# A change to a kernel

A Trainium2 kernel in raw Bass. Each change is traced through the code before it is run; then its result is given, and at the end why.

## The inputs

From the reference program:

~~~python
D_MODEL = 1024
BATCH = 1
SEQ = 256
DEPTH = 2
DEC_BATCH = 8
DEC_SEQ = 8
PAST_LEN = 2048
PAGE_SIZE = 128
D_MIX = 2 * D_MODEL
HG_WIDTH = D_MIX // 2
HG_KDIM = 128
HG_HEADS = HG_WIDTH // HG_KDIM
HG_VDIM = HG_WIDTH // HG_HEADS
HG_CHUNK = 32
LB_FLOOR = 1e-30
M_DINNER = D_MIX - HG_WIDTH
M_HEADDIM = 64
M_HEADS = M_DINNER // M_HEADDIM
M_DSTATE = 128
M_GROUPS = 2
CONV_W = 4
CONV_DIM = M_DINNER + 2 * M_GROUPS * M_DSTATE
M_CHUNK = 64
DT_MIN = 0.001
DT_MAX = 0.1
D_FF = 2816
EPS = 1e-6
PROJ_SIZES = (HG_HEADS * HG_KDIM, HG_HEADS * HG_KDIM, HG_HEADS * HG_VDIM, HG_HEADS * HG_VDIM, M_DINNER, CONV_DIM, M_HEADS)
D_PROJ = sum(PROJ_SIZES)
PROJ_SPLITS = tuple(int(s) for s in np.cumsum(PROJ_SIZES)[:-1])
kernel_name = "hymba_hgrn2_mamba2_macaron_step"
_drawn_inputs = setup_inputs
def setup_inputs(seed: int = 0) -> dict:
    key = jax.random.key(seed)
    ks = jax.random.split(key, 24)
    f32 = jnp.float32
    def nrm(k, shape, fan):
        return jax.random.normal(k, shape, f32) * (fan ** -0.5)
    def gauss(k, shape, s=1.0):
        return jax.random.normal(k, shape, f32) * s
    dt = jnp.exp(jax.random.uniform(ks[9], (DEPTH, M_HEADS), f32) * (math.log(DT_MAX) - math.log(DT_MIN)) + math.log(DT_MIN))
    return {
        "x_prompt": gauss(ks[0], (BATCH, SEQ, D_MODEL)),
        "x_sample": gauss(ks[1], (DEC_BATCH, DEC_SEQ, D_MODEL)),
        "state_hgrn": gauss(ks[2], (DEPTH, DEC_BATCH, HG_HEADS, HG_KDIM, HG_VDIM), 0.5),
        "state_ssm": gauss(ks[3], (DEPTH, DEC_BATCH, M_HEADS, M_HEADDIM, M_DSTATE), 0.5),
        "state_conv": gauss(ks[4], (DEPTH, DEC_BATCH, CONV_W - 1, CONV_DIM)),
        "w_in": nrm(ks[5], (DEPTH, D_MODEL, D_PROJ), D_MODEL),
        "hg_lb_logits": gauss(ks[6], (DEPTH, HG_HEADS * HG_KDIM)),
        "conv_w": nrm(ks[7], (DEPTH, CONV_W, CONV_DIM), CONV_W),
        "conv_b": gauss(ks[8], (DEPTH, CONV_DIM), 0.02),
        "dt_bias": dt + jnp.log(-jnp.expm1(-dt)),
        "a_log": jnp.log(jax.random.uniform(ks[10], (DEPTH, M_HEADS), f32, minval=1.0, maxval=16.0)),
        "d_skip": 1.0 + gauss(ks[11], (DEPTH, M_HEADS), 0.1),
        "hg_norm_w": 1.0 + gauss(ks[12], (DEPTH, HG_WIDTH), 0.05),
        "ssm_norm_w": 1.0 + gauss(ks[13], (DEPTH, M_DINNER), 0.05),
        "w_out": nrm(ks[14], (DEPTH, D_MIX, D_MODEL), D_MIX),
        "ffn1_w_gate": nrm(ks[15], (DEPTH, D_MODEL, D_FF), D_MODEL),
        "ffn1_w_up": nrm(ks[16], (DEPTH, D_MODEL, D_FF), D_MODEL),
        "ffn1_w_down": nrm(ks[17], (DEPTH, D_FF, D_MODEL), D_FF),
        "ffn2_w_gate": nrm(ks[18], (DEPTH, D_MODEL, D_FF), D_MODEL),
        "ffn2_w_up": nrm(ks[19], (DEPTH, D_MODEL, D_FF), D_MODEL),
        "ffn2_w_down": nrm(ks[20], (DEPTH, D_FF, D_MODEL), D_FF),
        "norm_gain": 1.0 + gauss(ks[21], (DEPTH, 6, D_MODEL), 0.05),
    }
def setup_inputs(seed=0):
    import zlib
    import numpy as np
    out = dict(_drawn_inputs(seed))
    spreads = {}
    factors = {}
    for name, (base, spread) in spreads.items():
        noise = np.random.default_rng([zlib.crc32(name.encode()), seed]).standard_normal(out[name].shape)
        drawn = base * np.exp(spread * noise) if base else spread * noise
        out[name] = __import__('jax').numpy.asarray(drawn.astype(out[name].dtype))
    for name, factor in factors.items():
        out[name] = (out[name] * factor).astype(out[name].dtype)
    return out
~~~

## The kernel

This version passes the check below. Parts that the changes do not touch are left out, as marked.

~~~python
from contextlib import ExitStack
import concourse.bass as bass
from concourse import mybir
F32 = mybir.dt.float32
F32R = mybir.dt.float32r
I32 = mybir.dt.int32
U8 = mybir.dt.uint8
ACT = mybir.ActivationFunctionType
ALU = mybir.AluOpType
ds = bass.ds
P = 128
LAYERS = 2
# ... lines 13 to 17 left out
T = SEQ + NS
# ... lines 19 to 23 left out
MH, HD = 16, 64
# ... lines 25 to 61 left out
ROWS = ((slice(0, 128), slice(0, 2)), (slice(0, 64), slice(2, 3)))
class Signal:
    def __init__(self, ctx, nc, name, per_layer, before=0):
        self.sem = ctx.enter_context(nc.semaphore(name))
        self.per_layer, self.before = per_layer, before
    def after(self, l, n):
        return l * self.per_layer + (n + self.before)
# ... lines 69 to 71 left out
def build(nc, a, o, ctx):
    base = (nc.sbuf_base + 31) // 32 * 32
    top = nc.sbuf_usable_end
    def place(name, shape, dtype, at):
        size = 4 if dtype in (F32, F32R, I32) else 1
        n = size
        for s in shape[1:]:
            n *= s
        assert at + n <= top, (name, at + n, top)
        return nc.alloc_sbuf_tensor_at(name, shape, dtype, offset=at), (at + n + 31) // 32 * 32
    at = base
    X, at = place("X", [P, DT_, T], F32, at)
    at_xh = at
    XH, at = place("XH", [P, DT_, T], F32R, at)
    at_xl = at
    XL, at = place("XL", [P, DT_, T], F32R, at)
    at_hh = at
    HH, at = place("HH", [P, FT, T], F32R, at)
    at_hl = at
    HL, at = place("HL", [P, FT, T], F32R, at)
    RAW, at = place("RAW", [P, 2, UNIT], F32, at)
    WH, at = place("WH", [P, 2, UNIT], F32R, at)
    WL, at = place("WL", [P, 2, UNIT], F32R, at)
    IDENT, at = place("IDENT", [P, P], F32, at)
    ONES, at = place("ONES", [P, P], F32, at)
    TRI, at = place("TRI", [P, P], F32, at)
    USTR, at = place("USTR", [P, P], F32, at)
    TRI8, at = place("TRI8", [NS, NS], F32, at)
    USTR8, at = place("USTR8", [NS, NS], F32, at)
    TRI8P, at = place("TRI8P", [NS, P], F32, at)
    MASKC, at = place("MASKC", [P, TREE_END, 32], U8, at)
    BLK4, at = place("BLK4", [NS, NB // 2], F32, at)
    SEL, at = place("SEL", [P, HG, P], F32, at)
    PALL, at = place("PALL", [P, LAYERS, C_END], F32, at)
    PAR, at = place("PAR", [P, C_END], F32, at)
    EPST, at = place("EPST", [P, 1], F32, at)
# ... lines 108 to 118 stand in the diff
    REM, at = place("REM", [P, 4, MH], F32, at)
    DREM, at = place("DREM", [P, 2, MH], F32, at)
    CUMS, at = place("CUMS", [P, 3, MH], F32, at)
    arena = at
    XROW, e = place("XROW", [P, 3, D], F32, arena)
    PROWA, ep = place("PROWA", [NROW_A, LAYERS, P], F32, at_hl)
    PROWB, ep = place("PROWB", [48, LAYERS, P], F32, ep)
    PROWC, ep = place("PROWC", [1, 3, LAYERS, MH], F32, ep)
    LBW, ep = place("LBW", [P, 8, 8], F32, ep)
    IT, e = place("IT", [P, P], I32, e)
    IS, e = place("IS", [P, P], I32, e)
    IX, e = place("IX", [P, P], I32, e)
    FIT, e = place("FIT", [P, P], F32, e)
    FIX, e = place("FIX", [P, P], F32, e)
    FGE, e = place("FGE", [P, 8, P], F32, e)
    IBK, e = place("IBK", [NS, NB], I32, e)
    FB, e = place("FB", [NS, 2, NB], F32, e)
    MASK, e = place("MASK", [P, 8, P], U8, e)
    MS, e = place("MS", [P, DT_, T], F32, arena)
    SQ, e = place("SQ", [P, DT_, T], F32, e)
    at_sg = e
    SG, e = place("SG", [P, 2, 2, T], F32, e)
    HF, e = place("HF", [P, 2, 2, T], F32, e)
    SR, e = place("SR", [P, 2, 2, T], F32, e)
    XN = MS
    YROW, _ = place("YROW", [P, 3, D], F32, at_sg)
    PRE0, e = place("PRE0", [P, HG, T], F32, arena)
# ... lines 146 to 221 left out
    PS = ctx.enter_context(nc.psum_tensor("PS", [P, 8, 512], F32))
# ... lines 223 to 226 left out
    def sig(name, per_layer=0, before=0):
        return Signal(ctx, nc, name, per_layer, before)
# ... lines 229 to 285 left out
    vm_ready = sig("vm_ready", HH_)
    upd_ready = sig("upd_ready", HH_)
    decayed = sig("decayed", HH_)
    snew_ready = sig("snew_ready", HH_)
    qm_ready = sig("qm_ready", 2 * 3)
    qs_ready = sig("qs_ready", HH_)
    yt_ready = sig("yt_ready", HH_)
    o_ready = sig("o_ready", HH_)
    sqo_ready = sig("sqo_ready", HH_)
    ostat_ready = sig("ostat_ready", 2)
    oroot_ready = sig("oroot_ready", 2)
    orinv_ready = sig("orinv_ready", 2)
    obc_ready = sig("obc_ready", 8)
    gor_ready = sig("gor_ready", 8)
    ohg_ready = sig("ohg_ready", HH_, 1)
    ohh_ready = sig("ohh_ready", 2)
    ohl_ready = sig("ohl_ready", 2, 1)
    wdt_in = sig("wdt_in", 16)
    wdt_zero = sig("wdt_zero")
    dsel_ready = sig("dsel_ready")
    ah_ready = sig("ah_ready", 8)
    al_ready = sig("al_ready", 8)
    fs_ready = sig("fs_ready", 2)
    dtp_ready = sig("dtp_ready", 1)
    dtr_ready = sig("dtr_ready", 1)
    dturn_ready = sig("dturn_ready", 1)
    dt_step = sig("dt_step", 20)
# ... lines 313 to 319 stand in the diff
    pads_ready = sig("pads_ready", 3)
    xb_ready = sig("xb_ready", 12)
    z_ready = sig("z_ready", 4)
    acc_ready = sig("acc_ready", CT)
    tap_ready = sig("tap_ready", 3 * CT)
    xc_ready = sig("xc_ready", 6)
    cs_ready = sig("cs_ready", 2)
    csturn_ready = sig("csturn_ready", 1)
    co_ready = sig("co_ready", 1)
    co_stored = sig("co_stored", 32)
    xturn_ready = sig("xturn_ready", 3)
    dtx_ready = sig("dtx_ready", 7)
    btok_ready = sig("btok_ready", 3)
    g_ready = sig("g_ready", 2)
    st_used = sig("st_used", PAIRS)
    gm_ready = sig("gm_ready", 3)
    wx_ready = sig("wx_ready", 2)
    bmk_ready = sig("bmk_ready", 2)
    ht1p_ready = sig("ht1p_ready", 1)
    ht1_ready = sig("ht1_ready", 1)
    span_ready = sig("span_ready", 2 * PAIRS)
    seg_ready = sig("seg_ready", PAIRS)
    e_ready = sig("e_ready", 4 * PAIRS)
    st_ready = sig("st_ready", 2 * PAIRS)
    ms_in = tuple(sig(f"ms_in{s}", 16 * n) for s, n in enumerate((3, 3, 2)))
    ms_stored = tuple(sig(f"ms_stored{s}", 16 * n, 16) for s, n in enumerate((3, 3, 2)))
    hts_turned = sig("hts_turned", PAIRS)
    hts_ready = sig("hts_ready", PAIRS)
    y_ready = sig("y_ready", PAIRS)
    cm_ready = sig("cm_ready", 5)
# ... lines 350 to 377 left out
    def _(sp):
# ... lines 379 to 426 left out
                fetch_rows(l, a["w_out"], unit(U_OUT + i), i * 256)
            sp.wait_ge(xc_ready.sem, xc_ready.after(l, 2))
            ssm_state_in(l, 2)
            for i in range(PAIRS):
                ssm_states_out(l, i)
                if i + 3 < PAIRS:
                    ssm_state_in(l, i + 3)
                if i == 4:
                    fetch_rows(l, a["w_out"], unit(U_OUT + 3), 3 * 256)
            for i in range(2):
                fetch_rows(l, a["w_out"], unit(U_OUT + 4, i), i * 512 + 1024)
                fetch_rows(l, a["w_out"], unit(U_OUT + 5, i), i * 512 + 1280)
            ffn(l, U_UP2, U_DOWN2, "ffn2_w_gate", "ffn2_w_up", "ffn2_w_down")
        for c in range(4):
            d = slice(2 * P * c, 2 * P * c + 2 * P)
            sp.wait_ge(yout_ready.sem, 2 * c + 2)
            sp.dma_start(o["y_prompt"][0, :, d].rearrange("(n p) d -> p n d", p=P), YROW[:, 0:2, d]).then_inc(y_stored.sem, 16)
            sp.dma_start(o["y_sample"].rearrange("b t d -> (b t) d")[:, d], YROW[0:NS, 2, d]).then_inc(y_stored.sem, 16)
        sp.wait_ge(y_stored.sem, 128)
    @block.gpsimd
    def _(pool):
        nc.gpsimd.iota(IT[:], pattern=[[1, P]], base=0, channel_multiplier=0).then_inc(iota_done.sem, 1)
        nc.gpsimd.iota(IS[:], pattern=[[0, P]], base=0, channel_multiplier=1).then_inc(iota_done.sem, 1)
        nc.gpsimd.iota(IBK[:], pattern=[[-SL, NB]], base=0, channel_multiplier=1).then_inc(iota_done.sem, 1)
        nc.gpsimd.memset(WDT[:, :, MH:32], 0.0).then_inc(wdt_zero.sem, 1)
        pool.wait_ge(const_step.sem, 8)
        nc.gpsimd.tensor_tensor(DSEL[:], IDENT[:, 0:MH], IDENT[:, 32:32 + MH], ALU.add).then_inc(dsel_ready.sem, 1)
# ... lines 454 to 459 stand in the diff
        def parted_queries(l, g):
            pool.wait_ge(w_ready.sem, w_ready.after(l, g * 16 + 16))
            nc.gpsimd.memset(QM[:], 0.0).then_inc(qm_ready.sem, 1)
            pool.wait_ge(qm_ready.sem, qm_ready.after(l, 3 * g + 1))
            for r in range(2):
                c = slice(SL * r, SL * r + SL)
                nc.gpsimd.tensor_copy(
                    QM[:, r].rearrange("p h (j c) -> p h j c", c=32)[:, :, :, c],
                    W[:, 0, :, SEQ:T].rearrange("p h (j c) -> p h j c", c=2 * SL)[:, :, :, c]).then_inc(qm_ready.sem, 1)
        def hgrn(l, g):
            if g == 0:
                pool.wait_ge(unit_done.sem, unit_done.after(l, U_IN + 1))
                pool.wait_ge(ohl_ready.sem, ohl_ready.after(l, 0))
            else:
                pool.wait_ge(w_ready.sem, w_ready.after(l, 16))
            one = ONES[:, 0:1].rearrange("p (a b) -> p a b", a=1).broadcast_to([P, HG, T])
            nc.gpsimd.tensor_tensor(SUF[:], one, one, ALU.mult).then_inc(hgz_ready.sem, 1)
            nc.gpsimd.memset(APR[:], 0.0).then_inc(hgz_ready.sem, 1)
            nc.gpsimd.memset(ASM[:], 0.0).then_inc(hgz_ready.sem, 1)
            nc.gpsimd.memset(APC[:], 0.0).then_inc(hgz_ready.sem, 1)
            pool.wait_ge(hgz_ready.sem, hgz_ready.after(l, g * 5 + 4))
            nc.gpsimd.memset(VTOK[NS:P, 2, :], 0.0).then_inc(hgz_ready.sem, 1)
            pool.wait_ge(hgz_ready.sem, hgz_ready.after(l, g * 5 + 5))
            for h in range(HG):
                pool.wait_ge(vtok_ready.sem, vtok_ready.after(l, g * 3 + 2))
                if h:
                    pool.wait_ge(upd_ready.sem, upd_ready.after(l, g * 4 + h))
                if g == 1 and h == 0:
                    pool.wait_ge(ohl_ready.sem, ohl_ready.after(l, 1))
                nc.gpsimd.tensor_tensor(VM[:], *blocked(VTOK[0:NS, 2, h * KD:(h + 1) * KD], KD),
                                        ALU.mult).then_inc(vm_ready.sem, 1)
                if h == 0:
                    parted_queries(l, g)
                if g == 1 and h == 0:
                    nc.gpsimd.memset(XB[:, :, 0:CW - 1], 0.0).then_inc(zeros_ready.sem, 1)
                pool.wait_ge(qs_ready.sem, qs_ready.after(l, g * 4 + h + 1))
                s = HSIN[g][h % 3]
                nc.gpsimd.tensor_tensor(
                    s[:], s[:],
                    PROJ[g][0][:, h, SEQ + SL - 1:T:SL].rearrange("p (b o) -> p b o", o=1).broadcast_to([P, NB, KD]),
                    ALU.mult).then_inc(decayed.sem, 1)
        def blocked_keys(g):
            nc.gpsimd.tensor_tensor(
                BMK[:], BTOK[0:NS, 2, g * P:(g + 1) * P].rearrange("p (o v) -> p o v", o=1).broadcast_to([NS, NB // 2, P]),
                BLK4[:].rearrange("p (b o) -> p b o", o=1).broadcast_to([NS, NB // 2, P]), ALU.mult).then_inc(bmk_ready.sem, 1)
        def mamba(l):
            pool.wait_ge(xb_ready.sem, xb_ready.after(l, 12))
            pool.wait_ge(upd_ready.sem, upd_ready.after(l, 8))
            nc.gpsimd.tensor_tensor(CS[:, :, 0:3], XB[:, :, SEQ:PADP],
                                    ONES[:, 0:1].rearrange("p (a b) -> p a b", a=1).broadcast_to([P, CT, 3]),
                                    ALU.mult).then_inc(cs_ready.sem, 1)
            nc.gpsimd.tensor_copy(
                CS[:, :, 3:27].rearrange("p c (b j) -> p c b j", j=3),
                XB[:, :, PADP:].rearrange("p c (b j) -> p c b j", j=PADS)[:, :, :, SL:]).then_inc(cs_ready.sem, 1)
            pool.wait_ge(hs_stored[2].sem, hs_stored[2].after(l, 32))
            nc.gpsimd.memset(CM[:], 0.0).then_inc(cm_ready.sem, 1)
            pool.wait_ge(cm_ready.sem, cm_ready.after(l, 1))
            pool.wait_ge(rem_ready.sem, rem_ready.after(l, 3))
            pool.wait_ge(xc_ready.sem, xc_ready.after(l, 6))
            for r in range(2):
                c = slice(SL * r, SL * r + SL)
                nc.gpsimd.tensor_copy(
                    CM[:, :, r].rearrange("p g (j c) -> p g j c", c=32)[:, :, :, c],
                    XC[:, 10:12, SEQ:T].rearrange("p g (j c) -> p g j c", c=2 * SL)[:, :, :, c]).then_inc(cm_ready.sem, 1)
# ... lines 524 to 529 left out
            for j, n in enumerate(TURNS[:2]):
# ... lines 531 to 535 left out
                nc.gpsimd.tensor_tensor(
                    WX[0:tn, n, :].rearrange("p (h d) -> p h d", d=HD),
                    DTX[0:tn, n, :].rearrange("p (h d) -> p h d", d=HD),
                    REM[0:tn, n, :].rearrange("p (h o) -> p h o", o=1).broadcast_to([tn, MH, HD]),
                    ALU.mult).then_inc(wx_ready.sem, 1)
            for i in range(PAIRS):
# ... lines 542 to 545 left out
                nc.gpsimd.tensor_tensor(
                    s[:], s[:],
                    DEC[:, i % 2].rearrange("p (b o) -> p b o", o=1).broadcast_to([P, NB, P]),
# ... lines 549 to 552 left out
        def ffn(l, f):
            def pair(j, par):
                pool.wait_ge(sg_ready.sem, sg_ready.after(l, j) + 1)
                nc.gpsimd.tensor_tensor(SR[:, par], SG[:, par],
                                        RINV[:].rearrange("p (o t) -> p o t", o=1).broadcast_to([P, 2, T]),
# ... lines 558 to 569 left out
    def _(act):
# ... lines 571 to 669 left out
        def projected(l, g, c):
# ... lines 671 to 676 left out
            h = slice(2 * (c % 2), 2 * (c % 2) + 2)
            pre, kf, qf, vf, go = PROJ[g]
            if c < 2:
                if g == 0:
# ... lines 681 to 684 left out
                    h, ps = slice(0, HG), FS[:]
                nc.scalar.activation(pre[:, h], ps, ACT.Sigmoid).then_inc(fsig_ready.sem, 1)
                nc.scalar.activation(kf[:, h], ps, ACT.Sigmoid, scale=-1.0).then_inc(fsig_ready.sem, 1)
            elif c < 4:
                if g == 0 and c == 2:
                    return
                copy(qf[:, h], ps, QSCALE).then_inc(q_ready.sem, 1)
            elif c < 6:
                copy(vf[:, h], ps).then_inc(v_ready.sem, 1)
            else:
                nc.scalar.activation(go[:, h], ps, ACT.Silu).then_inc(go_ready.sem, 1)
            if g:
                split_hi(l, ahead(u))
        def conv_input(l, j):
            u = unit(U_IN + 16 + j)
            act.wait_ge(unit_done.sem, unit_done.after(l, u[1]) + 1)
            if j == 0:
                act.wait_ge(ohl_ready.sem, ohl_ready.after(l, 1))
            copy(XB[:, 2 * j:2 * j + 2, CW - 1:PADP], PS[:, 6:8, 0:SEQ]).then_inc(xb_ready.sem, 1)
            copy(XB[:, 2 * j:2 * j + 2, PADP:].rearrange("p c (b j) -> p c b j", j=PADS)[:, :, :, CW - 1:],
                 PS[:, 6:8, SEQ:T].rearrange("p c (b j) -> p c b j", j=SL)).then_inc(xb_ready.sem, 1)
            split_hi(l, ahead(u))
        def values(l, g):
            for j, n in enumerate(TURNS):
                tn = TILES[n][1]
                act.wait_ge(vturn_ready.sem, vturn_ready.after(l, g * 3 + j + 1))
                copy(VTOK[0:tn, n, :], PS[0:tn, (4, 5, 2)[j], :]).then_inc(vtok_ready.sem, 1)
        def newest_tap(l, q):
            if q == 0:
                act.wait_ge(pads_ready.sem, pads_ready.after(l, 3))
                act.wait_ge(zeros_ready.sem, zeros_ready.after(l, 1))
            act.wait_ge(xb_ready.sem, xb_ready.after(l, 4 * q + 4))
            for c in range(4):
                k = 4 * q + c
                nc.scalar.activation(ACC[q][:, c, 0:CVW], XB[:, k, CW - 1:XBW], ACT.Identity, bias=col(C_CB + k),
                                     scale=col(C_CW + 3 * CT + k)).then_inc(acc_ready.sem, 1)
        def conv_silu(l, q):
            act.wait_ge(tap_ready.sem, tap_ready.after(l, 12 * q + 12))
            nc.scalar.activation(XC[:, 4 * q:4 * q + 4, 0:SEQ], ACC[q][:, :, 0:SEQ], ACT.Silu).then_inc(xc_ready.sem, 1)
            nc.scalar.activation(
                XC[:, 4 * q:4 * q + 4, SEQ:].rearrange("p c (b j) -> p c b j", j=SL),
                ACC[q][:, :, PADP:].rearrange("p c (b j) -> p c b j", j=PADS)[:, :, :, 0:SL], ACT.Silu).then_inc(xc_ready.sem, 1)
        def gate(l, j):
            u = unit(U_IN + 22 + j)
            act.wait_ge(unit_done.sem, unit_done.after(l, u[1]) + 1)
            b = 4 if j == 1 else 6
            nc.scalar.activation(Z[:, 2 * j:2 * j + 2, :], PS[:, b:b + 2, 0:T], ACT.Silu).then_inc(z_ready.sem, 1)
            split_hi(l, ahead(u))
        def tops(l, g):
            act.wait_ge(picked.sem, picked.after(l, (g + 1) * TREE_END))
            for j in range(4):
                p = slice(32 * j, 32 * j + 32)
                copy(APR[p, :, :, p].rearrange("p n h t -> p (n h) t"), APC[p, 0:2].rearrange("p n h t -> p (n h) t")).then_inc(apr_ready.sem, 1)
            for j in range(2):
                p = slice(32 * j, 32 * j + 32)
                copy(ASM[p, :, p], APC[p, 2]).then_inc(apr_ready.sem, 1)
            act.wait_ge(score_ready.sem, score_ready.after(l, g * 8 + 7))
            for j in (0, 2):
                p, c = slice(32 * j, 32 * j + 32), slice(32 * j + 32, 32 * j + 64)
                copy(APR[p, :, :, c].rearrange("p n h t -> p (n h) t"),
                     PS[p, 0, 0:2 * HG * 32].rearrange("p (h t) -> p h t", t=32)).then_inc(apr_ready.sem, 1)
# ... lines 746 to 818 left out
        def mamba(l):
# ... lines 820 to 827 left out
            for r in (slice(0, MH), slice(32, 32 + MH)):
                copy(CUMT[r, :], PS[r, 0, 0:T]).then_inc(cum_ready.sem, 1)
            for r, n in ROWS:
                copy(CUMS[r, n], PS[r, 1, 64:112].rearrange("p (n h) -> p n h", h=MH)[:, n]).then_inc(cum_ready.sem, 1)
# ... lines 832 to 841 left out
            def decays(i):
# ... lines 843 to 850 left out
                for h in range(2):
                    r = slice(HD * h, HD * h + HD)
# ... lines 853 to 933 left out
        for c in range(4):
            d = slice(2 * P * c, 2 * P * c + 2 * P)
# ... lines 936 to 939 left out
    def _(dve):
        V = nc.vector
        def split_lo(l, u):
            slot, n, _ = u
            dve.wait_ge(hi_ready.sem, hi_ready.after(l, n) + 1)
            V.tensor_tensor(WL[:, slot, :], RAW[:, slot, :], WH[:, slot, :].bitcast(F32), ALU.subtract).then_inc(lo_ready.sem, 1)
# ... lines 946 to 959 left out
        V.tensor_tensor(FIT[:], IT[:], IS[:], ALU.subtract).then_inc(const_step.sem, 1)
        dve.wait_ge(const_step.sem, 4)
        V.tensor_copy(FIX[:], IX[:]).then_inc(const_step.sem, 1)
        V.tensor_scalar(IDENT[:], FIT[:], 0.0, None, ALU.is_equal).then_inc(const_step.sem, 1)
# ... lines 964 to 976 left out
        V.tensor_copy(MASK[:, 0], IDENT[:]).then_inc(const_step.sem, 1)
        V.tensor_tensor(MASK[:, 1:8], FGE[:, 0:7], FGE[:, 1:8], ALU.subtract).then_inc(const_step.sem, 1)
# ... lines 979 to 983 left out
        for j in range(4):
            p = slice(32 * j, 32 * j + 32)
            V.tensor_copy(MASKC[p], MASK[p, 0:TREE_END, p])
        for h in range(2):
            r, c = slice(32 * h, 32 * h + 32), slice(4 * h, 4 * h + 4)
            V.tensor_tensor(BLK4[r], FB[r, 0, c], FB[r, 1, c], ALU.subtract).then_inc((const_step, consts_done)[h].sem, 1)
# ... lines 990 to 1001 left out
        for h in range(2):
            r = slice(HD * h, HD * h + HD)
# ... lines 1004 to 1009 left out
        V.tensor_tensor(LBW[:, 3], LBW[:, 0], LBW[:, 2], ALU.subtract).then_inc(lb_step.sem, 1)
        V.tensor_tensor(LBW[:, 4], LBW[:, 1], LBW[:, 2], ALU.subtract).then_inc(lb_step.sem, 1)
        dve.wait_ge(params_done.sem, 9)
        def lower_bounds():
# ... lines 1014 to 1022 left out
            V.tensor_tensor(LBW[:, 0], LBW[:, 3], LBW[:, 3], ALU.subtract).then_inc(lb_step.sem, 1)
            dve.wait_ge(lb_step.sem, 9)
            V.tensor_tensor(LBW[:, 1], LBW[:, 5], LBW[:, 3], ALU.subtract).then_inc(lb_step.sem, 1)
# ... lines 1026 to 1030 left out
        def pre_norm(l):
            dve.wait_ge(rinv_ready.sem, rinv_ready.after(l, 3))
            def low(c):
                dve.wait_ge(xh_ready.sem, xh_ready.after(l, SPLIT_AT[1] + c + 1))
                V.tensor_tensor(XL[:, 2 * c:2 * c + 2], XN[:, 2 * c:2 * c + 2], XH[:, 2 * c:2 * c + 2].bitcast(F32),
                                ALU.subtract).then_inc(xl_ready.sem, 1)
# ... lines 1037 to 1044 left out
        def low_gained(l, i, n):
# ... lines 1046 to 1051 left out
            V.scalar_tensor_tensor(lo[:, k], X[:, k], gain(l, 2 * i, k), hi[:, k].bitcast(F32), ALU.mult, ALU.subtract
# ... lines 1053 to 1084 left out
        def ffn(l, f, up, down):
            def pair(j, par, hl, gate, up_):
# ... lines 1087 to 1089 left out
                V.tensor_tensor(SG[:, par], PS[:, 4 * par:4 * par + 2, 0:T],
                                RINV[:].rearrange("p (o t) -> p o t", o=1).broadcast_to([P, 2, T]), ALU.mult).then_inc(gr_ready.sem, 1)
# ... lines 1092 to 1097 left out
                V.tensor_tensor(HL[:, hl, :], HF[:, par], HH[:, hl, :].bitcast(F32), ALU.subtract).then_inc(hl_ready.sem, 1)
# ... lines 1099 to 1101 left out
            pair(11 * f + 10, 0, slice(20, 22), unit(up + 20), unit(up + 21))
# ... lines 1103 to 1116 left out
        def last(half, m):
            return (half[:, :, m - 1:m] if len(half.shape) == 3 else half[:, :, :, m - 1:m]).broadcast_to(list(half.shape))
        def pick(l, g, i):
            b = 3 * (i % 2)
            q = V.copy_predicated(APC[:, 0:2].rearrange("p n h t -> p (n h) t"), MASKC[:, i:i + 1, :].broadcast_to([P, 2 * HG, 32]),
                                  PS[:, b, 0:2 * HG * 32].rearrange("p (h t) -> p h t", t=32))
            if i < 4:
                q = V.copy_predicated(APC[0:NS, 2], MASKC[0:NS, i:i + 1, :].broadcast_to([NS, HG, 32]),
# ... lines 1125 to 1152 left out
        def hgrn(l, g):
# ... lines 1154 to 1216 left out
            c = slice(4 * g, 4 * g + 4)
            V.tensor_tensor(HL[:, c, :], SQO[:], HH[:, c, :].bitcast(F32), ALU.subtract).then_inc(ohl_ready.sem, 1)
            beside(15)
        def first_projected(l):
            dve.wait_ge(unit_done.sem, unit_done.after(l, U_IN + 2))
            for c in range(2):
                V.tensor_tensor(FS[:, 2 * c:2 * c + 2], PS[:, 2 * c:2 * c + 2, 0:T],
                                RINV[:].rearrange("p (o t) -> p o t", o=1).broadcast_to([P, 2, T]), ALU.mult).then_inc(fs_ready.sem, 1)
        def dt_first(l):
            dve.wait_ge(dturn_ready.sem, dturn_ready.after(l, 1))
            for r, n in ROWS:
                V.tensor_tensor(DTW[r, 0, n], PS[r, 0, T:T + 48].rearrange("p (n h) -> p n h", h=MH)[:, n],
                                PAR[r, C_DTB:C_DTB + MH].rearrange("p (o h) -> p o h", o=1).broadcast_to([r.stop, n.stop - n.start, MH]),
                                ALU.add).then_inc(dt_step.sem, 1)
            dve.wait_ge(dt_step.sem, dt_step.after(l, 2))
            for r, n in ROWS:
                V.scalar_tensor_tensor(DTW[r, 1, n], DTW[r, 0, n], -1.0, DTW[r, 0, n], ALU.mult, ALU.min).then_inc(dt_step.sem, 1)
        def dt_rest(l):
            def step(k, f):
                dve.wait_ge(dt_step.sem, dt_step.after(l, 2 * k))
                for r, n in ROWS:
                    f(r, n).then_inc(dt_step.sem, 1)
            dve.wait_ge(dt_exp.sem, dt_exp.after(l, 4))
            step(2, lambda r, n: V.tensor_scalar(DTW[r, 1, n], DTW[r, 2, n], 1.0, -1.0, ALU.add, ALU.add))
            step(3, lambda r, n: V.tensor_scalar(DTW[r, 4, n], DTW[r, 1, n], 1e-30, None, ALU.max))
            step(4, lambda r, n: V.reciprocal(DTW[r, 4, n], DTW[r, 4, n]))
            step(5, lambda r, n: V.tensor_tensor(DTW[r, 3, n], DTW[r, 3, n], DTW[r, 4, n], ALU.mult))
            step(6, lambda r, n: V.scalar_tensor_tensor(DTW[r, 3, n], DTW[r, 1, n], 0.0, DTW[r, 3, n], ALU.is_equal, ALU.add))
            step(7, lambda r, n: V.tensor_tensor(DTW[r, 3, n], DTW[r, 3, n], DTW[r, 2, n], ALU.mult))
            step(8, lambda r, n: V.scalar_tensor_tensor(DTT[r, n], DTW[r, 0, n], 0.0, DTW[r, 3, n], ALU.max, ALU.add))
            step(9, lambda r, n: V.tensor_tensor(
                AT[r, n], DTT[r, n],
                PAR[r, C_A:C_A + MH].rearrange("p (o h) -> p o h", o=1).broadcast_to([r.stop, n.stop - n.start, MH]), ALU.mult))
# ... lines 1250 to 1256 stand in the diff
                for h in range(2):
                    q = V.tensor_scalar(ST[:, i % 2, n, h] if n < 2 else STS[0:NS, i % 2, h], PS[0:tn, 4 + h, t0:t0 + tn],
                                        CUMS[0:tn, n, 2 * i + h:2 * i + h + 1], 0.0, ALU.subtract, ALU.min)
                if n:
# ... lines 1261 to 1266 stand in the diff
            spans(l, 0)
            dve.wait_ge(rem_ready.sem, rem_ready.after(l, 3))
            V.tensor_tensor(DREM[:, 0], DTT[:, 0, :], REM[:, 3, :], ALU.mult).then_inc(dtx_ready.sem, 1)
            V.tensor_tensor(DREM[:, 1], DTT[:, 1, :], REM[:, 1, :], ALU.mult).then_inc(dtx_ready.sem, 1)
            def scaled(out, j, tn, by):
                b = 3 if j == 1 else 0
                V.tensor_tensor(out.rearrange("p (h d) -> p h d", d=HD),
                                PS[0:tn, b:b + 2, :].rearrange("p b (h d) -> p (b h) d", d=HD),
                                by.rearrange("p (h o) -> p h o", o=1).broadcast_to([tn, MH, HD]),
                                ALU.mult).then_inc(dtx_ready.sem, 1)
            for j, n in enumerate(TURNS):
                tn = TILES[n][1]
                dve.wait_ge(xturn_ready.sem, xturn_ready.after(l, j + 1))
                scaled(DTX[0:tn, n, :], j, tn, DTT[0:tn, n, :])
                if j == 0:
                    dve.wait_ge(dtx_ready.sem, dtx_ready.after(l, 2))
                    scaled(WXB[:], j, tn, DREM[:, 0])
                if j == 2:
                    scaled(WX[:, 1, :], j, tn, DREM[:, 1])
            for j, n in enumerate(TURNS):
                tn = TILES[n][1]
                dve.wait_ge(g_ready.sem, g_ready.after(l, 2 if j == 2 else 1))
                tri = TRI if n < 2 else TRI8
                b, c = ((6, 0), (6, 2 * P), (7, 0))[j]
                V.tensor_tensor(GM[0:tn, n, :, 0:tn], PS[0:tn, b, c:c + 2 * P].rearrange("p (g t) -> p g t", g=2)[:, :, 0:tn],
                                tri[:].rearrange("p (o t) -> p o t", o=1).broadcast_to([tn, 2, tn]), ALU.mult).then_inc(gm_ready.sem, 1)
            dve.wait_ge(gm_ready.sem, gm_ready.after(l, 3))
            def weigh(i):
# ... lines 1295 to 1297 left out
                V.tensor_tensor(s, s, GM[:, 0:2, g:g + 1, :].broadcast_to([P, 2, 2, P]), ALU.mult).then_inc(st_ready.sem, 1)
                if 3 <= i < 7:
# ... lines 1300 to 1302 left out
                    c = slice(512 * (i - 3), 512 * (i - 3) + 512)
                    q = V.tensor_tensor(WL[:, slot, c], RAW[:, slot, c], WH[:, slot, c].bitcast(F32), ALU.subtract)
# ... lines 1305 to 1308 left out
                V.tensor_tensor(s, s, GM[0:NS, 2, g:g + 1, 0:NS].broadcast_to([NS, 2, NS]), ALU.mult).then_inc(st_ready.sem, 1)
# ... lines 1310 to 1337 left out
            for c in range(4):
# ... lines 1339 to 1341 left out
                V.tensor_tensor(HL[:, 8 + 2 * c:10 + 2 * c, :], Z[:, 2 * c:2 * c + 2], HH[:, 8 + 2 * c:10 + 2 * c, :].bitcast(F32),
                                ALU.subtract).then_inc(yl_ready.sem, 1)
            for i in range(4, 9):
                split_lo(l, unit(U_OUT + i))
        for l in range(LAYERS):
# ... lines 1347 to 1357 left out
            for c in range(8):
                if c == 1:
                    first_projected(l)
                if c == 2:
                    u = unit(U_IN + 2)
                    dve.wait_ge(unit_done.sem, unit_done.after(l, u[1]) + 1)
                    V.scalar_tensor_tensor(QF0[:, 0:2], PS[:, 4:6, 0:T], QSCALE,
                                           RINV[:].rearrange("p (o t) -> p o t", o=1).broadcast_to([P, 2, T]), ALU.mult, ALU.mult
# ... lines 1366 to 1385 left out
    def _(pe):
        def hold_clock(bank, count):
            for _ in range(count):
                q = pe.matmul(PS[:, bank, T:T + P], IDENT[:], IDENT[:], start=True, stop=True)
# ... lines 1390 to 1395 left out
        for n, (t0, tn) in enumerate(TILES):
            pe.wait_ge(x_rows_in[min(n, 1)].sem, 32 if n else 16)
            for k in range(DT_):
                c = (k % 4) * P
                q = pe.transpose(PS[:, 2 * n + k // 4, c:c + tn], XROW[0:tn, n, k * P:(k + 1) * P], IDENT[0:tn, 0:tn])
            q.then_inc(x_turned.sem, 1)
        pe.wait_ge(params_in.sem, 16 * 9)
        for l in range(LAYERS):
            pe.transpose(PS[:, 6, l * NROW_A:(l + 1) * NROW_A], PROWA[:, l, :], IDENT[0:NROW_A, 0:NROW_A])
            pe.transpose(PS[:, 7, l * 48:(l + 1) * 48], PROWB[:, l, :], IDENT[0:48, 0:48])
# ... lines 1406 to 1508 left out
            lhs, rhs = (PROJ[g][1][:], PROJ[g][2][:]) if i == 0 else (W[:, i % 2], W[:, i % 2])
            for n, (t0, tn) in enumerate(TILES if i < 4 else TILES[:2]):
                for h in range(HG):
                    for j, c0 in STRIPS[i][:tn // 32]:
                        c = (n * HG + h) * cn
                        q = pe.matmul(PS[32 * j:32 * j + 32, b, c:c + cn],
                                      lhs[:, h, t0 + 32 * j:t0 + 32 * j + 32], rhs[:, h, t0 + c0:t0 + c0 + cn], start=True, stop=True)
            q.then_inc(score_ready.sem, 1)
        def turn(src, n, bank, sem):
            t0, tn = TILES[n]
            for h in range(HG):
                q = pe.transpose(PS[0:tn, bank, h * KD:(h + 1) * KD], src[:, h, t0:t0 + tn], IDENT[:])
            q.then_inc(sem.sem, 1)
        def first_heads(l):
            for c in range(8):
                if c == 4:
                    pe.wait_ge(dt_step.sem, dt_step.after(l, 2))
                    pe.wait_ge(fs_ready.sem, fs_ready.after(l, 2))
                if c == 6:
                    pe.wait_ge(q_first.sem, q_first.after(l, 1))
                if c == 7:
                    pe.wait_ge(q_ready.sem, q_ready.after(l, 1))
                if c == 0:
                    by_arrival(l, unit(U_IN), (0, 1), 1)
                elif c < 3:
                    by_columns(l, unit(U_IN + c), (2 * c, 2 * c + 1), HH, HL)
                elif c == 3:
                    pe.wait_ge(xl_ready.sem, xl_ready.after(l, SPLIT_AT[2]))
                    half_unit(l, unit(U_IN + c), 6, 0)
                    pe.wait_ge(dtr_ready.sem, dtr_ready.after(l, 1))
                    pe.wait_ge(fs_ready.sem, fs_ready.after(l, 1))
                    pe.wait_ge(dsel_ready.sem, 3)
                    for n, (t0, tn) in enumerate(TILES):
                        q = pe.matmul(PS[0:tn, 0, T + n * MH:T + (n + 1) * MH], DTR[:, t0:t0 + tn], DSEL[:], start=True, stop=True)
                    q.then_inc(dturn_ready.sem, 1)
                    half_unit(l, unit(U_IN + c), 7, 1)
                else:
                    by_columns(l, unit(U_IN + c), (2 * (c % 4), 2 * (c % 4) + 1))
                if c == 2:
                    pe.wait_ge(wdt_in.sem, wdt_in.after(l, 16))
                    pe.wait_ge(xn_ready.sem, xn_ready.after(l, 8))
                    pe.wait_ge(rinv_ready.sem, rinv_ready.after(l, 3))
                    pe.wait_ge(wdt_zero.sem, 1)
                    for k in range(DT_):
                        j = 32 * (k % 4)
                        q = pe.matmul(PS[j:j + 32, 7, 0:T], WDT[:, k], XN[:, k], start=(k < 4), stop=(k >= 4))
                    q.then_inc(dtp_ready.sem, 1)
        def evacuated(l, u):
            return ((go_ready, 2), (fsig_ready, 4), (fsig_ready, 6), (q_ready, 2), (q_ready, 3), (v_ready, 3), (v_ready, 4), (go_ready, 3),
                    (go_ready, 4), *((xb_ready, 2 * j + 2) for j in range(6)))[u]
        def hgrn(l, g):
            def beside(place):
                for j, half in HALVES[place]:
                    if j <= LAST_UNIT[g]:
                        u = 8 * g + j
                        if half == 0:
                            s, n = evacuated(l, u)
                            pe.wait_ge(s.sem, s.after(l, n))
                        half_unit(l, unit(U_IN + 8 + u), 6 + half, half)
            pe.wait_ge(v_ready.sem, v_ready.after(l, g * 2 + 2))
            if g == 0:
                pe.wait_ge(go_ready.sem, go_ready.after(l, 1))
            if g:
# ... lines 1572 to 1591 left out
            if g == 1:
                for c in range(3):
                    q = pe.transpose(PS[:, 5, c * 96:(c + 1) * 96], CROW[:, c * P:(c + 1) * P], IDENT[0:96, 0:96])
# ... lines 1595 to 1603 left out
            for n, s in enumerate((sp1_ready, sp2_ready)):
# ... lines 1605 to 1607 left out
                for h in range(HG):
                    c = slice(h * KD, (h + 1) * KD)
# ... lines 1610 to 1612 left out
            for h in range(HG):
                c = slice(h * KD, (h + 1) * KD)
# ... lines 1615 to 1624 left out
                for r in range(2):
                    for j in range(4):
                        p = slice(32 * j, 32 * j + 32)
# ... lines 1628 to 1635 left out
                for b in range(2):
                    r = slice(32 * b, 32 * b + 32)
# ... lines 1638 to 1641 left out
                pe.matmul(PS[:, h, SEQ:T].rearrange("p (j c) -> p j c", c=2 * SL), YT[:, h % 2],
                          IDENT[:].rearrange("p (j c) -> p j c", c=32)[:, :, 0:2 * SL], start=False, stop=True,
# ... lines 1644 to 1651 left out
            pe.wait_ge(orinv_ready.sem, orinv_ready.after(l, g + 1))
            for h in range(HG):
                if h > 1:
                    pe.wait_ge(gor_ready.sem, gor_ready.after(l, g * 4 + h - 1))
                pe.matmul(PS[:, 4 + h % 2, 0:T], SEL[:, h], RTO[:], start=True, stop=True).then_inc(obc_ready.sem, 1)
                if h % 2:
                    beside(14 + h // 2)
        def mamba(l):
            for s in range(2):
                pe.wait_ge(gor_ready.sem, gor_ready.after(l, 7 + s))
                half_unit(l, unit(U_IN + 23), 4 + s, s)
            pe.wait_ge(ohg_ready.sem, ohg_ready.after(l, 8))
            pe.wait_ge(dt_step.sem, dt_step.after(l, 20))
            for n, (t0, tn) in enumerate(TILES):
                u = USTR if n < 2 else USTR8
                pe.matmul(PS[0:tn, 1, n * MH:(n + 1) * MH], u[:], AT[0:tn, n, :], start=True, stop=True)
            pe.matmul(PS[:, 1, 3 * MH:4 * MH], USTR[:], AT[:, 0, :], start=True, stop=False)
            pe.matmul(PS[:, 1, 3 * MH:4 * MH], ONES[:], AT[:, 1, :], start=False, stop=True)
            for n, (t0, tn) in enumerate(TILES):
                tri = TRI if n < 2 else TRI8
                pe.matmul(PS[0:tn, 1, (4 + n) * MH:(5 + n) * MH], tri[:], AT[0:tn, n, :], start=True, stop=True)
                for r in range(2):
                    q = pe.matmul(PS[32 * r:32 * r + MH, 0, t0:t0 + tn], AT[0:tn, n, :], tri[:], start=True, stop=True)
            q = pe.matmul(PS[:, 1, 7 * MH:8 * MH], TRI8P[:], AT[0:NS, 2, :], start=True, stop=True)
            q.then_inc(remp_ready.sem, 1)
            def running_sums(i):
                if i:
# ... lines 1679 to 1691 stand in the diff
            q.then_inc(csturn_ready.sem, 1)
            pe.wait_ge(z_ready.sem, z_ready.after(l, 2))
            running_sums(0)
            pe.wait_ge(z_ready.sem, z_ready.after(l, 3))
            def turned(j):
                t0, tn = TILES[TURNS[j]]
                b, bb = (3, 5) if j == 1 else (0, 2)
                for k in range(10):
                    c = (k % 4) * P
                    q = pe.transpose(PS[0:tn, (b + k // 4) if k < 8 else bb, c:c + P], XC[:, k, t0:t0 + tn], IDENT[:])
                q.then_inc(xturn_ready.sem, 1)
            half_unit(l, unit(U_IN + 25), 6, 0)
            pe.wait_ge(co_ready.sem, co_ready.after(l, 1))
            pe.wait_ge(xc_ready.sem, xc_ready.after(l, 6))
            turned(0)
            half_unit(l, unit(U_IN + 25), 7, 1)
            pe.wait_ge(span_ready.sem, span_ready.after(l, 2))
            pe.wait_ge(e_ready.sem, e_ready.after(l, 4))
            turned(1)
            pe.wait_ge(dtx_ready.sem, dtx_ready.after(l, 4))
            pe.wait_ge(btok_ready.sem, btok_ready.after(l, 1))
            turned(2)
            pe.wait_ge(z_ready.sem, z_ready.after(l, 4))
            for j, n in enumerate(TURNS):
                t0, tn = TILES[n]
                b, c = ((6, 0), (6, 2 * P), (7, 0))[j]
                for g in range(2):
# ... lines 1719 to 1731 left out
            def weighted_back(i):
                pe.wait_ge(yx_ready.sem, yx_ready.after(l, 4 * i + 4))
                pe.matmul(PS[:, 0, P:SEQ], YX[:, 0].rearrange("p h d -> p (h d)"), IDENT[:], start=False, stop=True,
                          skip_group_check=True)
                pe.matmul(PS[:, 0, SEQ:T].rearrange("p (j c) -> p j c", c=2 * SL), YX[:, 1].rearrange("p h d -> p (h d)"),
                          IDENT[:].rearrange("p (j c) -> p j c", c=32)[:, :, 0:2 * SL], start=False, stop=True,
                          skip_group_check=True).then_inc(y_ready.sem, 1)
            for i in range(PAIRS):
                g = i // 4
                cc = slice(i * P, (i + 1) * P)
# ... lines 1742 to 1744 left out
                for b in range(NB):
                    q = pe.transpose(PS[:, 6 + b // 4, (b % 4) * P:(b % 4 + 1) * P], SIN[i % 3][:, b], IDENT[:])
# ... lines 1747 to 1760 left out
                for b in range(2):
                    r = slice(32 * b, 32 * b + 32)
# ... lines 1763 to 1769 left out
                for r in range(2):
                    for j in range(4):
                        p = slice(32 * j, 32 * j + 32)
# ... lines 1773 to 1819 left out
        for c in range(4):
            pe.wait_ge(x_ready.sem, x_ready.after(LAYERS, 0) - 6 + 2 * c)
            for kk in range(2):
                for n, (t0, tn) in enumerate(TILES):
                    d = n * 2 * P + kk * P if n < 2 else kk * P
                    q = pe.transpose(PS[0:tn, 2 * c + n // 2, d:d + P], X[:, 2 * c + kk, t0:t0 + tn], IDENT[:])
# ... lines 1826 to 1844 left out
~~~

## The check

Each version is built for the chip and then run in the instruction-level simulator with its race detector on. The run must end, and the outputs must be finite and agree with the reference within bounds. A version can fail by a data race, a semaphore race, a deadlock, NaN or inf, wrong values, a read of memory that it has not written, or a refusal by the build. The simulator fills memory that was never written with NaN and refuses most reads of bytes that still belong to an earlier tile.

## Change 1, to the kernel above

~~~diff
--- before.py
+++ after.py
@@ -108,11 +108,12 @@
     FREE, at = place("FREE", [P, 1], F32, at)
     FREEV, at = place("FREEV", [P, 1], F32, at)
     at_cumt = at
-    CUMT, at = place("CUMT", [32 + MH, T], F32, at)
+    CUMT, at = place("CUMT", [32 + MH, T], F32R, at)
     DTR, _ = place("DTR", [P, T], F32, at_cumt)
     RINV, at = place("RINV", [P, T], F32, at)
     WDT, at = place("WDT", [P, DT_, 32], F32, at)
     DSEL, at = place("DSEL", [P, MH], F32, at)
+    PICK, at = place("PICK", [32 + MH, MH], F32R, at)
     DTT, at = place("DTT", [P, 3, MH], F32, at)
     DTW, at = place("DTW", [P, 5, 3, MH], F32, at)
     AT, at = place("AT", [P, 3, MH], F32, at)
@@ -313,7 +314,7 @@
     dt_exp = sig("dt_exp", 4)
     remp_ready = sig("remp_ready", 1)
     rem_ready = sig("rem_ready", 3)
-    cum_ready = sig("cum_ready", 4)
+    cum_ready = sig("cum_ready", 5)
     crow_in = sig("crow_in", 16)
     cturn_ready = sig("cturn_ready", 1)
     zeros_ready = sig("zeros_ready", 1)
@@ -454,6 +455,8 @@
         for j in (2, 3):
             pool.wait_ge(dsel_ready.sem, j - 1)
             nc.gpsimd.tensor_tensor(DSEL[:], DSEL[:], IDENT[:, 32 * j:32 * j + MH], ALU.add).then_inc(dsel_ready.sem, 1)
+        pool.wait_ge(dsel_ready.sem, 3)
+        nc.gpsimd.tensor_copy(PICK[:], DSEL[0:32 + MH]).then_inc(dsel_ready.sem, 1)
         def blocked(src, n):
             return (src.rearrange("p (o v) -> p o v", o=1).broadcast_to([NS, NB // 2, n]),
                     BLK4[:].rearrange("p (b o) -> p b o", o=1).broadcast_to([NS, NB // 2, n]))
@@ -1250,7 +1253,7 @@
         def spans(l, i):
             dve.wait_ge(seg_ready.sem, seg_ready.after(l, i + 1))
             if i == 0:
-                dve.wait_ge(cum_ready.sem, cum_ready.after(l, 4))
+                dve.wait_ge(cum_ready.sem, cum_ready.after(l, 5))
             if i > 1:
                 dve.wait_ge(st_used.sem, st_used.after(l, i - 1))
             for n, (t0, tn) in enumerate(TILES):
@@ -1261,6 +1264,10 @@
                     q.then_inc(span_ready.sem, 1)
         def mamba(l):
             for q in (1, 2):
+                if q == 2:
+                    dve.wait_ge(cum_ready.sem, cum_ready.after(l, 2))
+                    r = slice(32, 32 + MH)
+                    V.tensor_tensor(CUMT[r, :], PS[r, 0, 0:T], CUMT[r, :].bitcast(F32), ALU.subtract).then_inc(cum_ready.sem, 1)
                 for j in range(3):
                     older_tap(l, q, j)
                 split_lo(l, ahead(unit(U_IN + 22 + q)))
@@ -1679,13 +1686,12 @@
                     pe.wait_ge(span_ready.sem, span_ready.after(l, 2 * i))
                     pe.wait_ge(e_ready.sem, e_ready.after(l, 4 * i))
                 for h in range(2):
-                    r = slice(32 * h, 32 * h + MH)
-                    c = 32 * h + 2 * i + h
-                    q = pe.matmul(PS[:, 4 + h, 0:T], IDENT[r, c:c + 1].broadcast_to([MH, P]), CUMT[r, :], start=True, stop=True)
+                    c = 2 * i + h
+                    q = pe.matmul(PS[:, 4 + h, 0:T], PICK[:, c:c + 1].broadcast_to([32 + MH, P]), CUMT[:], start=True, stop=True)
                 q.then_inc(seg_ready.sem, 1)
             pe.wait_ge(z_ready.sem, z_ready.after(l, 1))
             by_columns(l, unit(U_IN + 24), (6, 7))
-            pe.wait_ge(cum_ready.sem, cum_ready.after(l, 4))
+            pe.wait_ge(cum_ready.sem, cum_ready.after(l, 5))
             pe.wait_ge(cs_ready.sem, cs_ready.after(l, 2))
             for c in range(CT):
                 q = pe.transpose(PS[0:27, c // 4, (c % 4) * P:(c % 4 + 1) * P], CS[:, c, :], IDENT[:])
~~~

### Trace

1. Hunks in order.
 - CUMT becomes F32R `[48, T]` at the same offset. PICK `[48, 16]` F32R is placed after DSEL, moving later tensors by 64 bytes.
 - `cum_ready` goes from 4 to 5 per layer.
 - Pool waits for `dsel_ready` 3, copies DSEL[0:48] into PICK and raises `dsel_ready` to 4.
 - DVE `spans` waits for 5 at i == 0.
 - DVE `mamba`, q == 2, waits for count 2, subtracts CUMT rows 32:48 from PS bank 0 rows 32:48 in place, and increments.
 - PE `running_sums` contracts 48 rows with PICK against the whole of CUMT into banks 4 and 5. PE waits for 5 before the CS transposes.

2. Values of PICK. DSEL begins as `IDENT[:, 0:MH] + IDENT[:, 32:32 + MH]`, then the blocks at 64 and 96 are added. Row p, column c is 1 where p mod 32 equals c. Rows 0..15 are an identity, rows 16..31 are zero, rows 32..47 are an identity. Column c = 2i + h runs 0, 1 for i = 0, 6, 7 for i = 3 and 14, 15 for i = 7, all inside 16. Each matmul therefore gives CUMT[c] + CUMT[32 + c] on all 128 output rows.

3. What does CUMT hold in rows 16..31, which no CUMT writer touches? NaN there would survive multiplication by zero. DTR lies on the same bytes at `at_cumt` and covers all 128 partitions. PE already reads `DTR[:, t0:t0 + tn]` with full K in the DT turn, after `dtr_ready`. The copy into DTR is not printed. Its source is built from WDT, whose columns 16..31 Pool sets to 0.0, and `PS[j:j + 32, 7, 0:T]` takes 32 output rows per strip, so rows 16..31 are zero before that copy. The full-K read needs finite DTR rows in the passing version. Zero times a finite value adds nothing, so these rows are written and harmless.

4. Values of hi and lo. PE writes the same product `AT.T @ tri` to rows 0:16 and 32:48 of bank 0. ACT copies both into CUMT, now rounding to F32R. DVE then computes PS[32:48] minus the rounded rows 32:48. Because the source sums and rounding are alike, this is the residue for rows 0:16 too. The high rows stay rounded and the low rows become the rounded residue, the split the kernel uses for WH and WL. The sum should keep nearly fp32 accuracy. `spans` subtracts CUMS, which comes from a separate fp32 matmul, and clamps with min 0; the residual error enters an exponent as a small absolute number. The Trainium skill does not give F32R's mantissa width, so this rests on the two-part split.

5. The DVE operands. One input is in PSUM and one in SBUF, so the rule of one PSUM tensor input in the Trainium skill (PSUM page) is met. All start at partition 32. The output has the shape and position of the SBUF input, element for element. F32R output with an F32 bitcast input is the form of `split_lo`. The new read follows ACT's write through `cum_ready`, not through queue order.

6. Count of `cum_ready`, layer 0. ACT's CUMT copies raise it to 1 and 2, and its CUMS copies add two more. DVE's increment can come only after its own wait for 2, so only ACT's first two can open that wait. The value 5 needs all five. Layer 1: the wait is for 7; layer 0's five were consumed by DVE's own `spans` wait, so the next two are ACT's again. PE waits for 10. The two printed waits for 4 both became 5. Any wait on this semaphore in omitted ACT or DVE lines cannot be checked.

7. Bank 0. At count 2 ACT has finished its CUMT reads and next reads `PS[r, 1, 64:112]`, bank 1. DVE reads bank 0, quadrant 1. Could PE be writing bank 0 then? After `remp_ready` it waits for `z_ready` and runs `by_columns(..., (6, 7))`. Its next bank 0 write is the CS transpose, behind `cum_ready.after(l, 5)`, which includes the DVE read. The raised PE wait orders that write and PE's later ones after the DVE read, though the transposes write only `PS[0:27, ...]`, quadrant 0.

8. Who orders the PICK copy before PE's reads? PE's `dsel_ready` wait stays at 3, so no wait names the fourth increment. PE does wait for `cs_ready.after(l, 2)` before `running_sums(0)`, and CS comes from Pool instructions issued far later than PICK. The GPSIMD page warns that cores do not wait for each other between instructions. Each core, though, starts N+1 only after its share of N, and an instruction completes only when all eight signal. Completion of the CS copy thus implies completion of PICK. DSEL's read by Pool is guarded by the added wait for 3. PE's old wait for 3 is still met by the first three, which Pool serializes; a fourth arriving early changes nothing.

9. Does the new DVE wait close a cycle? Count 2 needs PE's `remp_ready`, which needs `dt_step` 20 and `ohg_ready` 8. `def mamba` on DVE has no `dt_rest` before its q loop, so those steps are issued before it. PE also needs `unit(U_IN + 23)` and its low part. The q == 1 trip has been completed before the wait. PE then stops at `cum_ready` 5; DVE's increment comes before q == 2's older taps, so PE's wait is not behind them. ACT's order before its CUMT copies is in omitted lines 820 to 827. A `conv_silu(l, 2)` there would need `tap_ready` 36, hence DVE's q == 2, and would hang. Nothing printed shows it. This remains the main open risk.

10. Overwriting of CUMT. In layer 1 DTR is rewritten after `dtp_ready`, issued by PE after layer 0's `running_sums(7)`; PE completes matmuls in program order. PE's layer 1 DTR reads end with `dturn_ready`, which feeds the DT chain and then AT, before ACT writes CUMT. The extra rows 16:32 follow the same order.

11. Matmul legality. Both operands are F32R, K = 48 from partition 0, M = 128 through a stride-0 column, N = 320 fp32, within the 512 of a bank. Output starts at partition 0. The old stationary was stride 0 as well, in F32; the FWL range of column steps on the TensorE page, -1,023 to 1,024, contains 0. The Pool cast of 0 and 1 to F32R is exact and SBUF to SBUF. Space growth is 64 bytes; the total cannot be formed from the printed lines.

12. Weighing. No certain fault was found. The remaining doubts are the hidden ACT order before count 2, an unseen stale `cum_ready` wait, and builder rules for F32R. The riskiest new access is DVE's read of bank 0 with the in-place write of CUMT, both covered by `pe.wait_ge(cum_ready.sem, cum_ready.after(l, 5))`. The forecast is a pass.

Verdict before the run: it passes the check (chance of passing: 82 in 100).

### Result

The version read memory that it had not written, or went out of bounds.

~~~text
RuntimeError: Attempt to read data for sbuf tensor CUMT_72 (id: 29) accessed memory that's potentially conflicting with
  - DTR_73 (line 81, 
~~~

## Trying a fix

The message, cut after "line 81, ", says a read of CUMT met bytes that still belong to DTR. Both start at `at_cumt`. ACT's two copies write CUMT rows 0:16 and 32:48 only, while DTR covers all 128 partitions. The changed `running_sums` matmul takes `CUMT[:]`, so it also reads rows 16:32, last written as DTR. Step 3 saw this but took finite bytes for enough; ownership is the fault. The old matmul read only `CUMT[r, :]`. With DTR left on these bytes and `CUMT[:]` read whole, the repair must write rows 16:32 through CUMT in every layer, after DTR's last read, with finite values. Widening ACT's first copy to rows 0:32 does so from a legal start partition. Splitting the contraction would put two row tiles on one PSUM bank. No other printed full CUMT read exists.

~~~diff
--- before.py
+++ after.py
@@ -829,5 +829,5 @@
             nc.scalar.activation(REM[:, 3], PS[:, 1, 48:64], ACT.Exp).then_inc(rem_ready.sem, 1)
             nc.scalar.activation(ECX[:], PS[:, 1, 80:144].rearrange("p (n c) -> p n c", c=32)[:, :, 0:MH], ACT.Exp).then_inc(ecx_ready.sem, 1)
-            for r in (slice(0, MH), slice(32, 32 + MH)):
+            for r in (slice(0, 32), slice(32, 32 + MH)):
                 copy(CUMT[r, :], PS[r, 0, 0:T]).then_inc(cum_ready.sem, 1)
             for r, n in ROWS:
~~~

Rows 0:48 are now all CUMT's before `cum_ready` reaches its count. Bank 0 rows 16:32 were written over columns 0:T by earlier full-height matmuls, so the copy takes finite stale sums, and PICK's zero rows cancel them. PE's next write there waits for `cum_ready`, and no count or space changes. The risks are a check on old PSUM bytes, or a later fault in the F32R accuracy or layer 1 that this one hid; a pass is likelier. Chance of passing: 83 in 100.

The patched version passed the check.

The pass confirms that ACT's wider copy makes rows 16:32 readable as CUMT in both layers, and no fault showed behind the first; the patched version was not run on a chip. The patch removes the refused read and gives up no part of the change. It satisfies the check's rule only: the rows it writes meet PICK's zeros, so it repairs no wrong number that a chip would likely have given. It copies leftover bank 0 sums, and that these are finite over all of 0:T rests partly on left-out lines. Zeroing rows 0:32 through CUMT after `dturn_ready`, ordered before ACT's copies, would avoid that.

## Why change 1 failed

The rule is the check's own: most reads of bytes that still belong to an earlier tile are refused, whatever value they hold, and this matmul's read of `CUMT[:]` is one of them. The old matmuls read `CUMT[r, :]` with 16-row slices, which kept them clear of the gap rows.

On a chip the failing version likely gives the right numbers (not run). PICK rows 16 to 31 are zero. The DTR rows there come from WDT columns 16 to 31, cleared by `memset(WDT[:, :, MH:32], 0.0)`, though the copy into DTR is not printed. Only the checker objects.

The trace in hindsight. Step 3 found the exact rows and the alias, then closed with "so these rows are written and harmless". It tested only whether the value was finite. The full-K DTR read that it cites goes through the name that wrote the bytes, so it excuses nothing. The two `place` lines at `at_cumt`, the slices `slice(0, MH)` and `slice(32, 32 + MH)` in ACT's copies, and `CUMT[:]` in the new matmul showed the refusal before the run.

Step 10's "The extra rows 16:32 follow the same order" holds for the order of PE's reads against the DTR writes, but that order does not make the rows CUMT's. Step 12 ranked DVE's access to bank 0 as riskiest and did not list these rows among the doubts. The counts in step 6 (7 and 10 in layer 1) and N = 320 in step 11 recount correctly. The hang that step 9 left open did not occur in the patched version, which keeps the same DVE wait for count 2.

To carry over. When a change merges sliced operands into one that spans the gap between them, list who wrote each gap row under that tensor's name; with an aliased tensor, a harmless leftover value does not satisfy this checker.
